# A change to a kernel

A Trainium2 kernel in raw Bass. Each change is traced through the code before it is run; then its result is given, and at the end why.

## The inputs

From the reference program:

~~~python
D_MODEL = 1024
BATCH = 1
SEQ = 512
DEPTH = 2
DEC_BATCH = 8
DEC_SEQ = 8
PAST_LEN = 4096
PAGE_SIZE = 128
POOL_WINDOWS = (2, 4, 8, 16)
POOL_GROUPS = 4
POOL_GW = D_MODEL // 16
POOL_W = POOL_GROUPS * POOL_GW
POOL_KEEP = max(POOL_WINDOWS) - 1
MLA_HEADS = 8
QK_NOPE = D_MODEL // 16
QK_ROPE = D_MODEL // 32
V_HEAD = D_MODEL // 16
Q_LORA = 3 * D_MODEL // 8
KV_LORA = D_MODEL // 4
ROPE_THETA = 10000.0
MLA_SCALE = (QK_NOPE + QK_ROPE) ** -0.5
Q_BLOCK = 128
GM_CHUNK = 128
GM_GROUPS = 4
GM_GC = D_MODEL // 16
GM_W = GM_GROUPS * GM_GC
D_FF = ((8 * D_MODEL // 3 + 255) // 256) * 256
CONV_W = 3
N_GATES = 3
IN_SIZES = (POOL_W, Q_LORA, KV_LORA, QK_ROPE, GM_W, GM_W, N_GATES * D_MODEL)
IN_COLS = sum(IN_SIZES)
IN_SPLITS = tuple(int(v) for v in np.cumsum(IN_SIZES)[:-1])
ALPHA = (2.0 * DEPTH) ** 0.25
BETA = (8.0 * DEPTH) ** -0.25
RMS_EPS = 1e-6
LN_EPS = 1e-5
kernel_name = "hybrid_pool_mla_gmlp_deepnorm_step"
~~~

The reference program's inputs, by name, type and shape:

~~~text
x_prompt: float32 [1, 512, 1024]
x_sample: float32 [8, 8, 1024]
cache_ckv: float32 [2, 320, 128, 256]
cache_kpe: float32 [2, 320, 128, 32]
state_pool: float32 [2, 8, 15, 256]
state_ffn: float32 [2, 8, 2, 5632]
page_table: int32 [8, 32]
w_in: float32 [2, 1024, 4512]
pool_w: float32 [2, 4, 64, 64]
pool_scale: float32 [2, 256]
w_pool_out: float32 [2, 256, 1024]
q_norm_g: float32 [2, 384]
w_uq: float32 [2, 384, 768]
kv_norm_g: float32 [2, 256]
w_uk: float32 [2, 256, 8, 64]
w_uv: float32 [2, 256, 8, 64]
w_mla_out: float32 [2, 512, 1024]
v_norm_g: float32 [2, 256]
v_norm_b: float32 [2, 256]
w_spatial: float32 [2, 4, 128, 128]
b_spatial: float32 [2, 4, 128]
w_gmlp_out: float32 [2, 256, 1024]
w_out: float32 [2, 1024, 1024]
ln1_g: float32 [2, 1024]
ln1_b: float32 [2, 1024]
w_up: float32 [2, 1024, 5632]
conv_w: float32 [2, 3, 5632]
conv_b: float32 [2, 5632]
w_down: float32 [2, 2816, 1024]
ln2_g: float32 [2, 1024]
ln2_b: float32 [2, 1024]
~~~

## The kernel

This version passes the check below. Parts that the changes do not touch are left out, as marked.

~~~python
from contextlib import ExitStack
import concourse.bass as bass
from concourse import mybir
F32 = mybir.dt.float32
F32R = mybir.dt.float32r
I32 = mybir.dt.int32
ALU = mybir.AluOpType
ACT = mybir.ActivationFunctionType
AX = mybir.AxisListType
P = 128
D = 1024
DT = D // P
SEQ = 512
DB, DS = 8, 8
NS = DB * DS
T = SEQ + NS
HT = T // 2
DEPTH = 2
PAGES = 32
WINDOWS = (2, 4, 8, 16)
KEEP = max(WINDOWS) - 1
HEADS, NOPE, ROPE, VH = 8, 64, 32, 64
QL, KL = 384, 256
QT, KT = QL // P, KL // P
FF = 2816
FT = FF // P
FH = FT // 2
SCALE = float((NOPE + ROPE) ** -0.5)
ALPHA = float((2.0 * DEPTH) ** 0.25)
RMS_EPS, LN_EPS = 1e-6, 1e-5
NEG = -1.0e30
KR0 = 256 + QL + KL
UV0 = KR0 + ROPE
GATE0 = UV0 + 512
EXTP = KEEP + SEQ
EXTS = KEEP + DS
EXT = EXTP + DB * EXTS
CVP, CVS = 2 + SEQ, 2 + DS
CV = CVP + DB * CVS
GP = 2
NG = PAGES // GP
NQ = 4
NU2 = DB * NG // NQ
HP = P // 2
ROPE_AT = (0, 2, 1, 3)
ROW = 2 * KL + HP
KEYS_AT = ROW
FROW = ROW + 4 * P
W_IN, W_UQ, W_MIX, W_OUT, W_FFN = 0, 12, 14, 46, 54
W_HALF = 2 * FH + DT
NW = W_FFN + 2 * W_HALF
# ... lines 52 to 57 stand in the diff
NU = 142
M_INA, M_IN, M_UQ, M_MIX, M_OUT, M_UPA = 0, 3, 9, 12, 36, 44
M_FFN, M_DOWN = (47, 62), (58, 73)
NM = 81
def _slots(u):
    if u < U_IN:
        return ((0, 0), (1, 1), (4, 2), (0, 3), (1, 0), (4, 1))[u]
    if U_IN <= u < U_IN + 2:
        return (u % 2, 2 + u % 2)
    if U_FFN[0] <= u < U_FFN[0] + 2:
        return (2 + u % 2, 2 + u % 2)
    if U_OUT <= u < U_UPA:
        return (u % 4, u % 4)
    if U_UPA <= u < U_FFN[0]:
        return ((0, 0), (1, 1), (2, 2), (3, 3), (0, 0), (1, 1))[u - U_UPA]
    if u >= U_DOWN[1]:
        n = u - U_DOWN[1]
        return ((0, 0), (1, 1), (5, 6 if n == 2 else 4), (6, 7 if n == 3 else 5))[n % 4]
    return (u % 2, u % 2)
RAW_OF = [_slots(u)[0] for u in range(NU)] * DEPTH
SPLIT_OF = [_slots(u)[1] for u in range(NU)] * DEPTH
LANDING = [RAW_OF[:u + 1].count(RAW_OF[u]) for u in range(DEPTH * NU)]
RAW_BEFORE = [max([v for v in range(u) if RAW_OF[v] == RAW_OF[u]], default=None) for u in range(DEPTH * NU)]
C_PS, C_QG, C_KG, C_VG, C_VB, C_1G, C_1B, C_2G, C_2B = 0, 2, 5, 7, 9, 11, 19, 27, 35
C_CW, C_CB = 43, 43 + 3 * 2 * FT
NPAR = C_CB + 2 * FT
N_STORES = 7
B_SP, B_WS, B_PW, B_BS, B_BD = 0, 2 * DB * KEEP, 2 * DB * KEEP + 512, 2 * DB * KEEP + 768, 2 * DB * KEEP + 1024
BRANCH_W = B_BD + 4 * NS
N_MEET = 1
CONST_COLS = [("ident", 128), ("rot", 128), ("cos", T), ("sin", T), ("triu", 128), ("cmask", 128),
              ("two_i", 64), ("bmask", 64), ("ones", 128), ("sel", 512), ("swap", 128),
              ("ramp", 32), ("invw", 2), ("maskn", 256), ("pmod", 1), ("rmask", 3)]
CONST_W = sum(n for _, n in CONST_COLS)
def build(nc, x_t, x_save, cache_wide, page_table, branch_in, w_uk, w_ukt, w_uv, state_ffn_t, params,
          w_units, consts, o_y, o_ckv, o_kpe, o_pool_p, o_pool_s, o_tail, o_gv):
    n_pool = cache_wide.shape[1] // HP
    ctx = ExitStack()
    with ctx:
        TB = T * 4
        top = [0]
# ... lines 99 to 116 left out
        X = at("X", [P, DT, T], F32, r_x)
# ... lines 118 to 120 left out
        Z = at("Z", [P, 10, T], F32, r_z)
# ... lines 122 to 137 left out
        OAC = at("OAC", [P, DB, KL], F32, r_m + 17 * TB)
# ... lines 139 to 141 left out
        RS = at("RS", [P, 3, T], F32, o); o += 3 * TB
# ... lines 143 to 154 left out
        YC = at("YC", [P, 2, T], F32, r_y + 2 * TB)
# ... lines 156 to 205 left out
        RN = at("RN", [P, T], F32, r_q + TB)
# ... lines 207 to 214 left out
        assert o <= r_z + 22528
        TAIL = at("TAIL", [P, 2 * FH, 18], F32, r_t)
        HH = at("HH", [P, FH, T], F32R, r_m)
        HL = at("HL", [P, FH, T], F32R, r_m + FH * TB)
        WS = [at(f"WS{n}", [P, UW if n in (0, 1, 5, 6) else D], F32, o) for n, o in
              enumerate((r_w, r_w + 3 * UW * 4, r_m + 16 * TB, r_m + 16 * TB + D * 4, r_t, r_q + 3 * TB, r_q + 3 * TB + UW * 4))]
        WH = [at(f"WH{n}", [P, D if n in (2, 3) else UW], F32R, o) for n, o in
              enumerate((r_w + UW * 4, r_w + 4 * UW * 4, r_y, r_q + 8192, r_z, r_z + 2 * UW * 4,
                         r_xs, r_xs + 2 * UW * 4))]
        WL = [at(f"WL{n}", [P, D if n in (2, 3) else UW], F32R, o) for n, o in
              enumerate((r_w + 2 * UW * 4, r_w + 5 * UW * 4, r_y + D * 4, r_q + 8192 + D * 4,
                         r_z + UW * 4, r_z + 3 * UW * 4, r_xs + UW * 4, r_xs + 3 * UW * 4))]
        CST = at("CST", [P, CONST_W], F32, r_c)
        PARS = at("PARS", [P, DEPTH * NPAR], F32, r_p)
        IDXS = at("IDXS", [P, 2, DB * NG], I32, r_i)
        PTB = at("PTB", [P, DB * PAGES], I32, r_z + 3 * TB)
        PTF = at("PTF", [P, 2, DB * NG], F32, r_z + 3 * TB + 1024)
        SPL = BRI[:, B_SP:B_WS].rearrange("p (i n) -> p i n", i=2)
        WSN = BRI[:, B_WS:B_PW].rearrange("p (g t) -> p g t", g=4)
        PWB = BRI[:, B_PW:B_BS].rearrange("p (i d) -> p i d", i=2)
        BDI = BRI[0:NS, B_BD:BRANCH_W].rearrange("p (g t) -> p g t", g=4)
        BSP = BRI[:, B_BS:B_BD].rearrange("p (i t) -> p i t", i=2)
        col, C = 0, {}
        for name, n in CONST_COLS:
            C[name] = CST[:, col:col + n]
            col += n
        KPZ1 = at("KPZ1", [P, SEQ], F32, r_m + 17 * TB + DB * KL * 4)
        assert DB * KL * 4 + SEQ * 4 <= 5 * TB
        KPZ = (KPF, KPZ1)
        PS = ctx.enter_context(nc.psum_tensor("PS", [P, 8, 512], F32))
        CREDIT = {
            "mm_done0": 1, "mm_done1": 1, "mm_free0": 1, "mm_free1": 1,
            "pv_mm": 3, "o_acc": 1,
            "e_free0": 1, "e_free1": 1,
        }
        S = {}
        for names in (
                "w_landed0 w_landed1 w_landed2 w_landed3 w_landed4 w_landed5 w_landed6 w_hi w_lo",
                "mm_done0 mm_done1 mm_free0 mm_free1",
                "met_pe met_act met_dve past",
                "consts params table x_in0 x_in1 x_in2 x_in3 x_in_b x_hi x_saved y_stored "
# ... lines 256 to 262 stand in the diff
                "g_landed0 g_landed1 g_landed2 g_landed3 qs_turned",
                "in_mm in_max in_exp in_turned in_pt in_pv in_set in_set_odd s_mm s_max s_exp p_turned "
                "pt_ev pv_mm o_acc cmb sw_mm cdf cex dg ol_mm ols",
                "wuk2_in pre_hi pre_lo kn_mm kn_hi kn_lo v_mm v_even v_odd",
                "a_s_mm a_max a_exp a_scaled a_turned a_pt0 a_pt1 a_pv yb_hi yb_lo",
                "xr_hi xr_lo y_hi y_lo m_sum m_hi m_lo",
                "sf_in e_prefix0 e_prefix1 e_free0 e_free1 c_ready silu h_ready h_hi h_lo",
        ):
            for name in names.split():
                S[name] = ctx.enter_context(nc.semaphore("s_" + name))
        def past(e):
            e.sem_inc(S["past"], 1)
        def raw_of(u):
            return RAW[u % 4]
        def score_bank(u):
            return 2 * (u % 2)
        def score_banks(u):
            return PS[:, score_bank(u):score_bank(u) + 2, 0:256]
        def landings(l, u):
            return (l * NU2 + u) // 4 + 1
        def prompt_unit(u):
            qt = 3 - u % 4
            return u // 4, qt, slice(qt * P, (qt + 1) * P)
        def meet(e, mine, l, k):
            e.drain().then_inc(S[mine], 1)
            for other in ("met_pe", "met_act", "met_dve"):
                e.wait_ge(S[other], l * N_MEET + k + 1)
            past(e)
        def half_of(half):
            return slice(half * HT, (half + 1) * HT)
        def param(l, c):
            return PARS[:, l * NPAR + c:l * NPAR + c + 1]
        def ln(n, half, k=DT):
            return (2 * n + half) * DT + k
        def h2(ap):
            return ap.rearrange("p (h t) -> p h t", h=2)
        def tile(tensor, i):
            return tensor[:, bass.ds(i, 1), :].rearrange("p o t -> p (o t)")
        def pair(par, rows=slice(0, P)):
            return PS[rows, 2 * par:2 * par + 2, 0:HT]
        def packed(par):
            return PS[:, 2 * par:2 * par + 2, :].rearrange("p b c -> p (b c)")[:, 512 - HT:512 + HT]
# ... lines 305 to 310 left out
        def _(sp):
# ... lines 312 to 327 left out
            for c in range(4):
                k = slice(2 * c, 2 * c + 2)
                sp.dma_start(X[:, k, 0:HT], x_t[:, k, 0:HT]).then_inc(S[f"x_in{c}"], 16)
            for l in range(DEPTH):
                for a in range(1 if l == 0 else 0, 6):
# ... lines 333 to 336 left out
                    if l == 0 and a in (3, 4):
                        k = slice(4 * (a - 3), 4 * (a - 2))
                        sp.dma_start(X[:, k, HT:T], x_t[:, k, HT:T]).then_inc(S["x_in_b"], 16)
# ... lines 340 to 350 left out
                for c in range(4):
                    k = slice(2 * c, 2 * c + 2)
                    sp.dma_start(X[:, k, :], (x_save if l else x_t)[:, k, :]).then_inc(S[f"x_in{c}"], 16)
                    if c == 1:
                        sp.wait_ge(S["a_s_mm"], (l + 1) * 16)
                        past(sp)
                        fetch(l, U_MIX + 1, W_MIX + 1, D)
                units(l, U_MIX + 2, W_MIX + 2, 30, D)
                sp.wait_ge(S["ol_mm"], (l + 1) * 2)
                past(sp)
                for u in range(16):
                    fetch(l, U_OUT + u, W_OUT + u % DT, D)
                for a in range(6):
                    fetch(l, U_UPA + a, W_FFN + 2 * UP_FIRST[a // 2] + a % 2, D)
                for m in range(2):
                    fetch(l, U_FFN[0] + m, W_FFN + m, D)
                units(l, U_FFN[0] + 2, W_FFN + 2, 2 * FH - 2, D)
                units(l, U_DOWN[0], W_FFN + 2 * FH, DT, UW)
                units(l, U_FFN[1], W_FFN + W_HALF, 2 * FH, D)
                for u in range(16):
                    fetch(l, U_DOWN[1] + u, W_FFN + W_HALF + 2 * FH + u % DT, UW)
            for half in range(2):
                for c in range(4):
                    k = slice(2 * c, 2 * c + 2)
                    sp.wait_ge(S["n_x"], ln(2 * DEPTH - 1, half, 2 * c + 2))
                    sp.dma_start(o_y[:, k, half_of(half)], X[:, k, half_of(half)]).then_inc(S["y_stored"], 16)
            sp.wait_ge(S["y_stored"], 128)
        @block.gpsimd
        def _(pool):
            for name, n in CREDIT.items():
                pool.sem_inc(S[name], n)
            def norm(l, n, m0):
                def sum_up(half, k):
                    u = 8 * half + k
                    pool.wait_ge(S[f"mm_free{u % 2}"], CREDIT[f"mm_free{u % 2}"] + l * NM + m0 + u // 2 + 1)
                    if k == 0:
                        return
                    h = half_of(half)
                    pool.tensor_tensor(XS[:, h], X[:, 0, h] if k == 1 else XS[:, h], X[:, k, h], ALU.add)
                    ins = pool.drain()
                    if k == (DT - 1, DT - 2)[half]:
                        ins.then_inc(S["n_xs"], 1)
                def sum_squares(half, k):
                    pool.wait_ge(S["n_sq"], ln(n, half, k + 1))
                    h = half_of(half)
                    pool.tensor_tensor(SS[:, h], LSQ[:, 0, h] if k == 1 else SS[:, h], LSQ[:, k, h], ALU.add)
# ... lines 397 to 402 stand in the diff
                    pool.tensor_scalar(X[:, k, h], X[:, k, h], param(l, (C_1B, C_2B)[n % 2] + k), None, ALU.add)\
                        .then_inc(S["n_x"], 1)
                last = n == 2 * DEPTH - 1
                for k in range(DT):
                    sum_up(0, k)
                for k in range(1, DT):
                    sum_squares(0, k)
                for k in range(DT - 1):
                    sum_up(1, k)
# ... lines 412 to 417 stand in the diff
                            if n % 2 == 1 and k % 4 == 3:
                                pool.wait_ge(S["n_x"], ln(n, half, k + 1))
                                ks = slice(k - 3, k + 1)
                                pool.dma_start(x_save[:, ks, half_of(half)], X[:, ks, half_of(half)])\
                                    .then_inc(S["x_saved"], 16)
            for l in range(DEPTH):
                for u in range(NU2):
                    b, j = u // 4, u % 4
                    if u == 0 and l == 0:
                        pool.wait_ge(S["mask"], 1)
                        pool.wait_ge(S["n_lo"], ln(0, 1))
                    if u == 0 and l > 0:
                        pool.wait_ge(S["x_saved"], 64 * l)
                    if u == 1:
                        pool.wait_ge(S["mm_done0"], CREDIT["mm_done0"] + l * NM + M_UQ + 2)
                        pool.wait_ge(S["w_lo"], l * NU + U_UQ + 2)
                    if u == 2:
                        for other in ("met_pe", "met_act", "met_dve"):
                            pool.wait_ge(S[other], l * N_MEET + 1)
                    if u >= 4:
                        pool.wait_ge(S["pv_mm"], CREDIT["pv_mm"] + l * NU2 + u - 3)
                    past(pool)
                    for q in range(NQ):
                        g = b * NG + NQ * j + q
                        pool.indirect_dma_start(
                            raw_of(u)[:, q, :], None, cache_wide.rearrange("l n c -> (l n) c"),
                            bass.IndirectOffsetOnAxis(ap=IDXS[:, l, g:g + 1], axis=0))\
                            .then_inc(S[f"g_landed{u % 4}"], 16)
                for n in range(4):
                    pool.wait_ge(S[f"g_landed{n}"], 16 * NQ * landings(l, NU2 - 4 + n))
                past(pool)
                norm(l, 2 * l, M_OUT)
                norm(l, 2 * l + 1, M_DOWN[1])
        @block.scalar
        def _(act):
            def copy(out, in_):
                return nc.scalar.activation(out, in_, ACT.Copy)
            def weight_hi(u, width=D):
                act.wait_ge(S[f"w_landed{RAW_OF[u]}"], LANDING[u] * WSTEP)
                copy(WH[SPLIT_OF[u]][:, 0:width], WS[RAW_OF[u]][:, 0:width]).then_inc(S["w_hi"], 1)
            def weight_hi_in_loop(par, landing, width=D):
                act.wait_ge(S[f"w_landed{par}"], landing * WSTEP)
                copy(WH[par][:, 0:width], WS[par][:, 0:width]).then_inc(S["w_hi"], 1)
            for k in range(DT):
                act.wait_ge(S[f"x_in{k // 2}"], 16)
                copy(XH[:, k, 0:HT], X[:, k, 0:HT]).then_inc(S["x_hi"], 1)
                if k in (1, 3, 7):
                    weight_hi(U_INA + (0, 1, 2)[(k + 1) // 4])
            act.dma_start(PTB[:, :], page_table.rearrange("b n -> (b n)").partition_broadcast(P))\
                .then_inc(S["table"], 16)
            act.dma_start(PARS[:, :], params.rearrange("p l n -> p (l n)")).then_inc(S["params"], 16)
            weight_hi(U_INA + 3)
            def squares(n, half, ks):
                h = half_of(half)
                for k in ks:
                    act.wait_ge(S["n_xc"], ln(n, half, k + 1))
                    nc.scalar.activation(LSQ[:, k, h], X[:, k, h], ACT.Square).then_inc(S["n_sq"], 1)
            def deviation_root(n, half):
                h = half_of(half)
                act.wait_ge(S["n_var"], 2 * n + half + 1)
                nc.scalar.activation(RN[:, h], RN[:, h], ACT.Sqrt).then_inc(S["n_std"], 1)
            def normal_hi(n, half, ks):
                h, b0 = half_of(half), (C_1B, C_2B)[n % 2]
                for k in ks:
                    if n < 0:
                        act.wait_ge(S["x_in_b"], 32)
                        copy(XH[:, k, h], X[:, k, h]).then_inc(S["x_hi"], 1)
                        continue
                    act.wait_ge(S["n_xn"], ln(n, half, k + 1))
                    if n == 2 * DEPTH - 1:
                        nc.scalar.activation(X[:, k, h], X[:, k, h], ACT.Identity,
                                             bias=param(n // 2, b0 + k)).then_inc(S["n_x"], 1)
                    else:
                        nc.scalar.activation(XH[:, k, h], X[:, k, h], ACT.Identity,
                                             bias=param(n // 2, b0 + k)).then_inc(S["n_hi"], 1)
            def half_passes(l, n, u0, m0, width):
                for u in range(16):
                    act.wait_ge(S[f"mm_done{u % 2}"], CREDIT[f"mm_done{u % 2}"] + l * NM + m0 + u // 2 + 1)
                    nxt = l * NU + u0 + u + 4
                    if nxt < DEPTH * NU:
                        if u == 15:
                            act.wait_ge(S["w_lo"], l * NU + u0 + 16)
                        if n % 2 == 1 and u == 2:
                            act.wait_ge(S["h_lo"], (l + 1) * 2 * FH)
                        weight_hi(nxt, width if u < 12 else D)
                    if u == 7:
                        squares(n, 0, (0, 1))
                    if u == 8:
                        squares(n, 0, (2, 3, 4))
                    if u == 9:
                        squares(n, 0, (5, 6, 7))
                        nc.scalar.preload_act_table(ACT.Sqrt)
                    if u == 10:
                        deviation_root(n, 0)
                    if u >= 12:
                        normal_hi(n, 0, (2 * (u - 12), 2 * (u - 12) + 1))
            def first_halves(l, n, u0, m0, u1, evict):
                def done(a):
                    act.wait_ge(S[f"mm_done{a % 2}"], CREDIT[f"mm_done{a % 2}"] + l * NM + m0 + a // 2 + 1)
                if n >= 0:
                    squares(n, 1, (0, 1, 2, 3))
                done(0)
                weight_hi(l * NU + u0 + 4)
                evict(0)
                if n >= 0:
                    squares(n, 1, (4, 5, 6, 7))
                    nc.scalar.preload_act_table(ACT.Sqrt)
                done(1)
                weight_hi(l * NU + u0 + 5)
                evict(1)
                done(2)
                evict(2)
                weight_hi(l * NU + u1)
# ... lines 531 to 542 left out
            for l in range(DEPTH):
                z_of = (8, 9, 0, 1, 2, None, None, 3, 4, 5, 6, 7)
                def first_half(a):
                    copy(Z[:, z_of[IN_FIRST[a]], 0:HT], PS[:, 2 * (a % 2), 0:HT]).then_inc(S["z_ev"], 1)
                    act.wait_ge(S["z_ev"], l * 16 + a + 1)
                    act.sem_inc(S[f"mm_free{a % 2}"], 1)
# ... lines 549 to 556 left out
                act.wait_ge(S["n_lo"], ln(2 * l, 1))
# ... lines 558 to 562 left out
                for m in range(12):
                    if m == 11:
                        act.wait_ge(S["q_lat"], l * 3 + 3)
# ... lines 566 to 573 left out
                    if m < 11:
                        weight_hi(l * NU + U_IN + m + 2, D if m < 10 else QT * 384)
                        if z_of[m] is not None:
                            evict(m)
                            act.wait_ge(S["z_ev"], l * 16 + 6 + (m + 1 if m < 5 else m - 1))
                            act.sem_inc(S[f"mm_free{m % 2}"], 1)
# ... lines 580 to 584 left out
                    if m == 4:
                        nc.scalar.activation(SQ[:, :, :], Z[:, 0:3, :], ACT.Square).then_inc(S["q_sq"], 1)
                    if m == 5:
                        act.wait_ge(S["v_var"], l + 1)
                        nc.scalar.activation(RS[:, 2, :], RS[:, 2, :], ACT.Sqrt).then_inc(S["v_std"], 1)
                        act.wait_ge(S["q_var"], l + 1)
                        nc.scalar.activation(RS[:, 0, :], RS[:, 0, :], ACT.Sqrt).then_inc(S["q_std"], 1)
                    if m == 6:
                        act.wait_ge(S["v_scaled"], l + 1)
                        for i in range(2):
                            ins = nc.scalar.activation(Z[:, 8 + i, :], Z[:, 8 + i, :], ACT.Identity,
                                                       bias=param(l, C_VB + i),
                                                       scale=param(l, C_VG + i))
                        ins.then_inc(S["v_norm"], 1)
# ... lines 599 to 606 left out
                    if m == 8:
                        nc.scalar.activation(SQV[:, :, :], Z[:, 3:5, :], ACT.Square).then_inc(S["kv_sq"], 1)
                    if m == 9:
                        act.wait_ge(S["kv_var"], l + 1)
                        nc.scalar.activation(RS[:, 1, :], RS[:, 1, :], ACT.Sqrt).then_inc(S["kv_std"], 1)
                    if m == 10:
# ... lines 613 to 618 left out
                        nc.scalar.activation(h2(YA[:, 0, :]), pair(3), ACT.Copy, scale=param(l, C_PS))\
# ... lines 620 to 622 left out
                act.sem_inc(S["mm_free1"], 1)
# ... lines 624 to 628 left out
                def rope_tile(u, par, count):
# ... lines 630 to 632 left out
                    act.sem_inc(S[f"mm_free{par}"], 1)
# ... lines 634 to 636 left out
                act.wait_ge(S["kv_lat"], l + 1)
# ... lines 638 to 656 left out
                nc.scalar.activation(h2(YA[:, 1, :]), pair(2), ACT.Copy, scale=param(l, C_PS + 1))\
# ... lines 658 to 668 left out
                for ct in range(KT):
                    dst = QSF[:, ct, :].rearrange("p (b i e t) -> p i e b t", b=DB, i=4, e=2)[:, :, 0, :, :]
                    ins = copy(dst, PS[:, 4, ct * 256:(ct + 1) * 256].rearrange("p (i b t) -> p i b t", i=4, b=DB))
                ins.then_inc(S["qs_even"], 1)
# ... lines 673 to 688 left out
                for e in range(2):
                    half = slice(64 * e, 64 * e + 64)
                    ins = copy(OAC[half, 4 + e:7 + e:2, :], PS[half, 6, :].rearrange("p (t c) -> p t c", t=2))
                ins.then_inc(S["in_set_odd"], 1)
# ... lines 693 to 745 left out
                def rows_hi(k):
                    act.wait_ge(S[f"x_in{k // 2}"], 16 * (l + 2))
                    copy(XH[:, k, :], X[:, k, :]).then_inc(S["xr_hi"], 1)
# ... lines 749 to 830 left out
                for hf in range(2):
                    first = 2 * len(UP_FIRST) if hf == 0 else 0
                    for j in range(first):
                        up_tile(hf, j, D, UP_FIRST.index(j) if j in UP_FIRST else None)
# ... lines 835 to 853 left out
        def _(pe):
# ... lines 855 to 858 left out
            def halves(ks, halves_of, w, xh, xl, out, last, begin=None):
                for k in ks:
                    if begin:
                        begin(k)
                    for part in range(2):
                        for half in halves_of:
                            for x in (xh, xl) if part == 0 else (xh,):
                                mm = pe.matmul(out(half), w(part, k), x(k)[:, half_of(half)],
# ... lines 867 to 890 left out
            def feature_sum(n, half, l, m0):
                h = half_of(half)
                pe.wait_ge(S["n_xs"], 2 * n + half + 1)
                mm = pe.matmul(PS[:, 4 + half, 0:HT], C["ones"], XS[:, h], start=True, stop=(half == 0))
                if half == 1:
                    pe.wait_ge(S["mm_free1"], CREDIT["mm_free1"] + l * NM + m0 + 8)
                    mm = pe.matmul(PS[:, 4 + half, 0:HT], C["ones"], X[:, DT - 1, h], start=False, stop=True)
                mm.then_inc(S["n_sum"], 1)
            def square_sum(n, half):
                h = half_of(half)
                pe.wait_ge(S["n_sqs"], 2 * n + half + 1)
                mm = pe.matmul(PS[:, 6 + half, 0:HT], C["ones"], SS[:, h], start=True, stop=(half == 0))
                if half == 1:
                    pe.wait_ge(S["n_sq"], ln(n, half))
# ... lines 905 to 907 left out
            def square_sum_by_tile(n, half):
                for k in range(DT):
                    pe.wait_ge(S["n_sq"], ln(n, half, k + 1))
                    mm = pe.matmul(PS[:, 6 + half, 0:HT], C["ones"], LSQ[:, k, half_of(half)],
# ... lines 912 to 926 left out
            def first_halves(l, n, u0, m0, ended, at0=0):
                for a in range(6):
                    among = {0: (4, lambda: feature_sum(n, 1, *ended)), 3: (0, lambda: square_sum(n, 1))}.get(a) if n >= 0 else None
                    tile_of(l, u0 + a, SPLIT_OF[u0 + a], m0 + a // 2, a % 2, DT, of(XH), of(XL),
                            parts="n_lo" if a == 0 else None, before=ln(n + 1, 0, 0), at0=at0, only=(0,), among=among)
            ident = C["ident"]
            for l in range(DEPTH):
                first_halves(l, 2 * l - 1, U_INA, M_INA, (l - 1, M_DOWN[1]))
                for m in range(12):
                    tile_of(l, U_IN + m, SPLIT_OF[U_IN + m], M_IN + m // 2, m % 2, DT, of(XH), of(XL),
                            parts="n_lo" if m == 0 else None, before=ln(2 * l, 1, 0), only=(1,) if m in IN_FIRST else (0, 1))
# ... lines 938 to 945 left out
                    if m == 5:
                        pe.wait_ge(S["q_sq"], l + 1)
                        sum_over_features(4, [SQ[:, k, :] for k in range(3)]).then_inc(S["q_ss"], 1)
                    if m == 7:
                        pe.wait_ge(S["v_norm"], l + 1)
                        pe.wait_ge(S["q_var"], l + 1)
# ... lines 952 to 973 left out
                    if m == 9:
                        pe.wait_ge(S["kv_sq"], l + 1)
                        pe.wait_ge(S["yc_bias"], l + 1)
                        sum_over_features(6, [SQV[:, k, :] for k in range(2)]).then_inc(S["kv_ss"], 1)
                    if m == 10:
# ... lines 979 to 984 left out
                        pe.wait_ge(S["kv_var"], l + 1)
# ... lines 986 to 1216 left out
                first_halves(l, 2 * l, U_UPA, M_UPA, (l, M_OUT), 512 - HT)
                for hf in range(2):
                    first = 2 * len(UP_FIRST) if hf == 0 else 0
                    for j in range(first):
                        for par in range(2):
                            tile_of(l, U_FFN[0] + 2 * j + par, SPLIT_OF[U_FFN[0] + 2 * j + par], M_FFN[0] + j, par, DT, of(XH), of(XL),
                                    parts="n_lo" if j == par == 0 else None, before=ln(2 * l + 1, 1, 0), at0=512 - HT,
                                    only=(1,) if j in UP_FIRST else (0, 1))
                    with pe.Fori(first, FH) as j:
                        for par in range(2):
                            tile_of(l, U_FFN[hf] + 2 * j + par, par, M_FFN[hf] + j, par, DT, of(XH), of(XL), at0=512 - HT)
                    if hf == 0:
                        with pe.Fori(0, DT // 2) as i:
                            for par in range(2):
                                tile_of(l, U_DOWN[0] + 2 * i + par, par, M_DOWN[0] + i, par,
                                        FH, of(HH), of(HL), parts="h_lo", before=l * 2 * FH)
                    else:
                        half_passes(l, 2 * l + 1, U_DOWN[1], M_DOWN[1], FH, of(HH), of(HL), "h_lo", (l * 2 + 1) * FH)
            feature_sum(2 * DEPTH - 1, 1, DEPTH - 1, M_DOWN[1])
            square_sum_by_tile(2 * DEPTH - 1, 1)
        @block.vector
        def _(dve):
            def lo(out, x, hi):
                return dve.tensor_tensor(out, x, hi.bitcast(F32), ALU.subtract)
            def weight_lo(u, width=D):
                dve.wait_ge(S["w_hi"], u + 1)
                lo(WL[SPLIT_OF[u]][:, 0:width], WS[RAW_OF[u]][:, 0:width], WH[SPLIT_OF[u]][:, 0:width])\
                    .then_inc(S["w_lo"], 1)
            def weight_lo_in_loop(u, par, width=D):
                dve.wait_ge(S["w_hi"], u + 1)
                lo(WL[par][:, 0:width], WS[par][:, 0:width], WH[par][:, 0:width]).then_inc(S["w_lo"], 1)
            def centre(n, half, ks):
                h = half_of(half)
                for k in ks:
                    dve.wait_ge(S["n_sum"], 2 * n + half + 1)
                    dve.scalar_tensor_tensor(out=X[:, k, h], in0=PS[:, 4 + half, 0:HT], scalar=-1.0 / D,
                                             in1=X[:, k, h], op0=ALU.mult, op1=ALU.add).then_inc(S["n_xc"], 1)
            def variance(n, half):
                dve.wait_ge(S["n_ss"], 2 * n + half + 1)
                dve.tensor_scalar(RN[:, half_of(half)], PS[:, 6 + half, 0:HT], 1.0 / D, LN_EPS, ALU.mult, ALU.add)\
                    .then_inc(S["n_var"], 1)
# ... lines 1258 to 1266 stand in the diff
                                         in1=RN[:, h], op0=ALU.mult, op1=ALU.mult).then_inc(S["n_xn"], 1)
            def normal_lo(n, half, k):
                if n == 2 * DEPTH - 1:
                    return
                if n < 0:
                    split_in(half, k)
                    return
                h = half_of(half)
                dve.wait_ge(S["n_hi"], ln(n, half, k + 1))
                dve.scalar_tensor_tensor(out=XL[:, k, h], in0=X[:, k, h], scalar=param(n // 2, (C_1B, C_2B)[n % 2] + k),
                                         in1=XH[:, k, h].bitcast(F32), op0=ALU.add, op1=ALU.subtract).then_inc(S["n_lo"], 1)
            def half_passes(l, n, u0, m0, width, residual):
                for u in range(16):
                    par, half, k = u % 2, u // 8, u % 8
                    dve.wait_ge(S[f"mm_done{par}"], CREDIT[f"mm_done{par}"] + l * NM + m0 + u // 2 + 1)
                    x = X[:, k, half_of(half)]
                    dve.scalar_tensor_tensor(out=x, in0=x, scalar=residual, in1=PS[:, 2 * par + half, 0:HT],
                                             op0=ALU.mult, op1=ALU.add).then_inc(S[f"mm_free{par}"], 1)
                    if u == 11:
                        inverse_root(n, 0)
                    if u >= 12:
                        scaled(n, 0, 2 * (u - 12))
                        scaled(n, 0, 2 * (u - 12) + 1)
                    if u == 8:
                        centre(n, 0, (2, 3))
                    if u == 9:
                        centre(n, 0, (5, 6))
                    nxt = l * NU + u0 + u + 4
                    if nxt < DEPTH * NU:
                        weight_lo(nxt, width if u < 12 else D)
                    if u == 7:
                        centre(n, 0, (0, 1))
                    if u == 8:
                        centre(n, 0, (4,))
                    if u == 9:
                        centre(n, 0, (7,))
                    if u == 10:
                        variance(n, 0)
                    if u >= 12:
                        normal_lo(n, 0, 2 * (u - 12))
                        normal_lo(n, 0, 2 * (u - 12) + 1)
# ... lines 1308 to 1333 left out
            def split_in(half, k):
                h = half_of(half)
                dve.wait_ge(S["x_hi"], 8 * half + k + 1)
                lo(XL[:, k, h], X[:, k, h], XH[:, k, h]).then_inc(S["n_lo"], 1)
# ... lines 1338 to 1342 left out
            def page_rows():
# ... lines 1344 to 1348 left out
                dve.drain()
                for ll in range(1, -1, -1):
                    dve.tensor_scalar(PTF[:, ll, :], PTF[:, 0, :], float(HP), C["pmod"], ALU.mult, ALU.add)
                    dve.drain()
                dve.tensor_scalar(PTF[:, 1, :], PTF[:, 1, :], float(n_pool * HP), None, ALU.add)
                dve.drain()
                dve.tensor_copy(IDXS[:, :, :], PTF[:, :, :])
                dve.wait_ge(S["params"], 16)
            for l in range(DEPTH):
                first_halves(l, 2 * l - 1, U_INA, U_IN)
                def branch_set_up():
# ... lines 1360 to 1366 left out
                    dve.tensor_tensor(WST[:, :, :], WSN, C["triu"].rearrange("p (o t) -> p o t", o=1).to_broadcast([P, 4, P]),
                                      ALU.mult)
                    dve.tensor_tensor(BDW[:, :, :], BDI, C["bmask"][0:NS, :].rearrange("p (o c) -> p o c", o=1)
                                      .to_broadcast([NS, 4, NS]), ALU.mult).then_inc(S["mask"], 1)
# ... lines 1371 to 1376 left out
                def mean_square(k, bank, n, eps, sem):
                    dve.tensor_scalar(h2(RS[:, k, :]), pair(bank), 1.0 / n, eps, ALU.mult, ALU.add).then_inc(S[sem], 1)
                def inverse(k):
                    dve.reciprocal(RS[:, k, :], RS[:, k, :])
                    dve.drain()
                def deviation(i):
                    for e, src in ((0, T1), (1, T2)):
                        half = slice(64 * e, 64 * e + 64)
                        inv = C["invw"][half, i:i + 1]
                        dve.scalar_tensor_tensor(out=DD[half, i, 0:SEQ], in0=src[half, i, KEEP:EXTP], scalar=inv,
                                                 in1=EX[half, i, KEEP:EXTP], op0=ALU.mult, op1=ALU.subtract)
                        ins = dve.scalar_tensor_tensor(
# ... lines 1389 to 1391 left out
                            op0=ALU.mult, op1=ALU.subtract)
                    ins.then_inc(S["dd"], 1)
                for m in range(11):
# ... lines 1395 to 1398 left out
                    if m == 2:
                        dve.wait_ge(S["v_sum"], l + 1)
                        for i in range(2):
                            ins = dve.scalar_tensor_tensor(out=h2(Z[:, 8 + i, :]), in0=pair(2), scalar=-1.0 / 256,
                                                           in1=h2(Z[:, 8 + i, :]), op0=ALU.mult, op1=ALU.add)
                        ins.then_inc(S["v_centred"], 1)
# ... lines 1405 to 1407 left out
                    if m == 5:
                        dve.wait_ge(S["mm_done1"], CREDIT["mm_done1"] + l * NM + M_IN + 3)
                        pool_tile(0, 1)
                        dve.wait_ge(S["q_ss"], l + 1)
                        mean_square(0, 2, QL, RMS_EPS, "q_var")
                        dve.wait_ge(S["v_std"], l + 1)
                        inverse(2)
                        for i in range(2):
                            ins = dve.tensor_tensor(Z[:, 8 + i, :], Z[:, 8 + i, :], RS[:, 2, :], ALU.mult)
                        ins.then_inc(S["v_scaled"], 1)
                    if m == 6:
                        dve.wait_ge(S["mm_done0"], CREDIT["mm_done0"] + l * NM + M_IN + 4)
                        pool_tile(1, 0)
                        dve.wait_ge(S["q_std"], l + 1)
                        inverse(0)
                    if m == 7:
                        for k in range(QT):
                            dve.scalar_tensor_tensor(out=Z[:, k, :], in0=Z[:, k, :], scalar=param(l, C_QG + k),
                                                     in1=RS[:, 0, :], op0=ALU.mult, op1=ALU.mult).then_inc(S["q_lat"], 1)
                        dve.tensor_tensor(T1[:, :, 1:EXT], EX[:, :, 1:EXT], EX[:, :, 0:EXT - 1], ALU.add)
                        dve.drain()
                        dve.tensor_tensor(T2[:, :, 3:EXT], T1[:, :, 3:EXT], T1[:, :, 1:EXT - 2], ALU.add)
                        dve.drain()
                    if m == 8:
                        dve.tensor_tensor(T1[:, 1, 7:EXT], T2[:, 1, 7:EXT], T2[:, 1, 3:EXT - 4], ALU.add)
                        dve.drain()
                        dve.tensor_tensor(T2[64:P, 1, 15:EXT], T1[64:P, 1, 15:EXT], T1[64:P, 1, 7:EXT - 8], ALU.add)
                        dve.drain()
                        for i in range(2):
                            for e, src in ((0, T1), (1, T2)):
                                half = slice(64 * e, 64 * e + 64)
                                dve.tensor_tensor(src[half, i, KEEP:KEEP + 16], src[half, i, KEEP:KEEP + 16],
                                                  C["ramp"][half, 16 * i:16 * i + 16], ALU.mult)
                        dve.drain()
# ... lines 1442 to 1444 left out
                        for i in range(2):
# ... lines 1446 to 1449 left out
                            ins = dve.tensor_tensor(YC[:, i, SEQ:T].rearrange("p (b t) -> p b t", t=DS),
                                                    PS[:, 6, i * NS:(i + 1) * NS].rearrange("p (b t) -> p b t", t=DS),
                                                    bias[:, :, 0:DS].to_broadcast([P, DB, DS]), ALU.add)
                        ins.then_inc(S["yc_bias"], 1)
                    if m == 9:
                        dve.drain()
                        for i in range(2):
                            ins = dve.tensor_copy(T1[:, i, 0:DB * KEEP].rearrange("p (b k) -> p b k", b=DB),
                                                  seqs(EX[:, i, EXTP:EXT], EXTS)[:, :, DS:EXTS])
                        ins.then_inc(S["tl"], 1)
                        dve.wait_ge(S["kv_ss"], l + 1)
                        mean_square(1, 3, KL, RMS_EPS, "kv_var")
                        dve.wait_ge(S["kv_std"], l + 1)
                        inverse(1)
                        for k in range(KT):
                            ins = dve.scalar_tensor_tensor(out=Z[:, 3 + k, :], in0=Z[:, 3 + k, :],
                                                           scalar=param(l, C_KG + k),
                                                           in1=RS[:, 1, :], op0=ALU.mult, op1=ALU.mult)
                        ins.then_inc(S["kv_lat"], 1)
# ... lines 1469 to 1476 left out
                def rope_query(u):
                    dve.wait_ge(S["rq_mm"], l * 2 + u + 1)
                    dve.tensor_tensor(h2(ROT[:, u, :]), pair(3), h2(C["sin"]), ALU.mult).then_inc(S["rq_ev"], 1)
                    dve.tensor_tensor(QPE[:, u, :], QR[:, u, :], C["cos"], ALU.mult)
                    dve.drain()
# ... lines 1482 to 1484 left out
                dve.tensor_tensor(h2(ROT[:, 2, :]), pair(2), h2(C["sin"]), ALU.mult).then_inc(S["rot_read"], 1)
                dve.tensor_tensor(Z[:, 5, :], Z[:, 5, :], C["cos"], ALU.mult)
                dve.drain()
# ... lines 1488 to 1492 left out
                dve.tensor_tensor(YC[:, :, :], YC[:, :, :], Z[:, 6:8, :], ALU.mult).then_inc(S["yc"], 1)
# ... lines 1494 to 1508 left out
                for ct in range(KT):
                    dst = QSF[:, ct, :].rearrange("p (b i e t) -> p i e b t", b=DB, i=4, e=2)[:, :, 1, :, :]
                    ins = dve.tensor_copy(dst, PS[:, 5, ct * 256:(ct + 1) * 256].rearrange("p (i b t) -> p i b t", i=4, b=DB))
                ins.then_inc(S["qs_odd"], 1)
# ... lines 1513 to 1519 left out
                for j in range(2):
                    dve.tensor_scalar(QSP[j][:, :].rearrange("p (b h t) -> p h b t", b=DB, h=HEADS),
                                      PS[:, 3, :].rearrange("p (h b t) -> p h b t", b=DB, h=HEADS),
                                      C["rmask"][:, j:j + 1], None, ALU.mult)
# ... lines 1524 to 1528 left out
                dve.drain()
                for t in range(4):
                    out = PS[:, 7, t * NS:(t + 1) * NS]
                    dve.tensor_scalar(out, out, -SCALE, None, ALU.mult, ALU.min,
                                      accum_out=MXI[:, t:t + 1]).then_inc(S["in_max"], 1)
                dve.drain()
# ... lines 1535 to 1547 left out
                dve.drain().then_inc(S["in_set"], 1)
# ... lines 1549 to 1551 left out
                def maximum(u):
# ... lines 1553 to 1555 left out
                    dve.tensor_scalar(s0, s0, -SCALE, NMX[:, b, j:j + 1], ALU.mult, ALU.min,
                                      accum_out=NMX[:, b, j + 1:j + 2]).then_inc(S["s_max"], 1)
                def accumulate(u):
# ... lines 1559 to 1565 left out
                    dve.scalar_tensor_tensor(out=LR[:, b:b + 1], in0=LR[:, b:b + 1], scalar=al, in1=SU[:, b, j:j + 1],
                                             op0=ALU.mult, op1=ALU.add)
                    dve.scalar_tensor_tensor(out=OAC[:, b, :], in0=OAC[:, b, :], scalar=al, in1=PS[:, 7, 0:KL],
                                             op0=ALU.mult, op1=ALU.add).then_inc(S["o_acc"], 1)
                def maxima(v):
# ... lines 1571 to 1574 left out
                    dve.drain()
                    dve.tensor_reduce(MAX[:, 0, v, :], PS[:, 4:6, 0:n], AX.X, ALU.max)
                    dve.drain()
                    dve.tensor_scalar(MAX[:, 1, v, :], MAX[:, 0, v, :], -SCALE, None, ALU.mult)\
                        .then_inc(S["a_max"], 1)
                def scale(v):
                    n = prompt_unit(v)[2].stop
                    for e in range(2):
# ... lines 1583 to 1585 left out
                        dve.drain()
                        dve.tensor_scalar(pp, pp, SUM[:, 1, v, e:e + 1], None, ALU.mult).then_inc(S["a_scaled"], 1)
# ... lines 1588 to 1614 left out
                def rows_lo(k):
                    dve.wait_ge(S["xr_hi"], l * DT + k + 1)
                    lo(XL[:, k, :], X[:, k, :], XH[:, k, :]).then_inc(S["xr_lo"], 1)
# ... lines 1618 to 1622 left out
                dve.drain()
# ... lines 1624 to 1633 left out
                def merge_weights():
# ... lines 1635 to 1638 left out
                    dve.drain()
# ... lines 1640 to 1642 left out
                    dve.tensor_tensor(CDF[:, 0, :], CEX[:, 0, :], CMB[:, 1, :], ALU.mult)
                    dve.tensor_tensor(CDF[:, 1, :], CEX[:, 1, :], swapped[:, 1, :], ALU.mult)
                    dve.drain()
                    dve.tensor_tensor(CWT[:, 1, :], CDF[:, 0, :], CDF[:, 1, :], ALU.add)
                    dve.drain()
                    dve.reciprocal(CWT[:, 1, :], CWT[:, 1, :])
                    dve.drain()
                    dve.tensor_tensor(CWT[:, 0, :], CWT[:, 1, :], CEX[:, 0, :], ALU.mult)
                    dve.drain()
                    dve.tensor_tensor(DG[:, :, :], C["two_i"].rearrange("p (o q) -> p o q", o=1).to_broadcast([P, DB, NS]),
                                      CWT[:, 0, :].rearrange("p (b o) -> p b o", o=1).to_broadcast([P, DB, NS]), ALU.mult)\
# ... lines 1654 to 1662 left out
                def mix_tile(i, first=False):
# ... lines 1664 to 1672 left out
                    dve.drain()
                    dve.wait_ge(S["mm_done1"], CREDIT["mm_done1"] + m + 2)
                    dve.wait_ge(S["mm_free0"], CREDIT["mm_free0"] + m + 1)
                    dve.tensor_tensor(h2(MX[:, :]), pair(1), h2(SIG[:, 0, :]), ALU.mult)\
# ... lines 1677 to 1679 left out
                    dve.tensor_tensor(h2(MT[:, :]), pair(0), h2(SIG[:, 1, :]), ALU.mult)\
                        .then_inc(S["mm_free0"], 1)
                    dve.drain()
                    dve.tensor_tensor(MX[:, :], MX[:, :], MT[:, :], ALU.add)
                    dve.drain()
                    dve.wait_ge(S["mm_done1"], CREDIT["mm_done1"] + m + 3)
                    dve.tensor_tensor(h2(MT[:, :]), pair(1), h2(SIG[:, 2, :]), ALU.mult)\
                        .then_inc(S["mm_free1"], 1)
                    weight_lo_in_loop(u + 5, 1)
                    dve.drain()
# ... lines 1690 to 1701 left out
                def up_tile(hf, j, width, halved=False, last=False):
                    n0 = (l * 2 + hf) * FH + j
                    u0 = l * NU + U_FFN[hf] + 2 * j
                    for par in range(2):
# ... lines 1706 to 1713 left out
                        dve.tensor_scalar(cc, e[:, 2:CV], tap(2), PARS[:, bass.ds(l * NPAR + C_CB + c, 1)],
                                          ALU.mult, ALU.add)
                        dve.tensor_copy(TAIL[:, bass.ds(par * FH + j, 1), 0:2]
                                        .rearrange("p o k -> p (o k)"), e[:, SEQ:CVP])
                        dve.drain()
                        if halved:
                            weight_lo_in_loop(u0 + 2 + par, par, width)
                        dve.scalar_tensor_tensor(out=cc, in0=e[:, 1:CV - 1], scalar=tap(1), in1=cc,
                                                 op0=ALU.mult, op1=ALU.add)
# ... lines 1723 to 1725 left out
                        dve.drain()
                        dve.scalar_tensor_tensor(out=cc, in0=e[:, 0:CV - 2], scalar=tap(0), in1=cc,
                                                 op0=ALU.mult, op1=ALU.add).then_inc(S[f"e_free{par}"], 1)
                        if par == 0:
                            dve.drain().then_inc(S["c_ready"], 1)
                            if not halved:
                                weight_lo_in_loop(u0 + 2, 0, width)
                    dve.drain()
                    dve.wait_ge(S["silu"], n0 + 1)
                    dve.tensor_tensor(HX[:, 0:SEQ], SL[:, 0:SEQ], CC[:, 1, 0:SEQ], ALU.mult)
                    dve.tensor_tensor(HX[:, SEQ:T].rearrange("p (b t) -> p b t", b=DB),
                                      seqs(SL[:, CVP:CV], CVS)[:, :, 0:DS],
                                      seqs(CC[:, 1, CVP:CV], CVS)[:, :, 0:DS], ALU.mult)\
# ... lines 1739 to 1744 left out
                for hf in range(2):
# ... lines 1746 to 1754 left out
                    if hf == 0:
                        dve.wait_ge(S["n_x"], ln(2 * l, 1))
                        for m in range(DT):
                            par = m % 2
                            dve.wait_ge(S[f"mm_done{par}"], CREDIT[f"mm_done{par}"] + l * NM + M_DOWN[0] + m // 2 + 1)
                            x = X[:, m, :]
                            dve.scalar_tensor_tensor(out=h2(x), in0=h2(x), scalar=ALPHA, in1=pair(par),
                                                     op0=ALU.mult, op1=ALU.add).then_inc(S[f"mm_free{par}"], 1)
                            weight_lo(l * NU + U_DOWN[0] + m + 2, UW if m < DT - 2 else D)
                        dve.drain()
# ... lines 1765 to 1774 left out
def _constants():
# ... lines 1776 to 1786 left out
    half = ROPE // 2
# ... lines 1788 to 1795 left out
    for r in range(4):
        c["sel"][:, r * P:(r + 1) * P] = p[:, None] == 32 * ROPE_AT.index(r) + p[None, :] % 32
# ... lines 1798 to 1909 left out
~~~

## The check

Each version is built for the chip and then run in the instruction-level simulator with its race detector on. The run must end, and the outputs must be finite and agree with the reference within bounds. A version can fail by a data race, a semaphore race, a deadlock, NaN or inf, wrong values, a read of memory that it has not written, or a refusal by the build. The simulator fills memory that was never written with NaN and refuses most reads of bytes that still belong to an earlier tile. The race detector takes semaphore waits and drains, with what follows from them, as order. Queue order serves between TensorE's matmuls and transposes, except in the row-tile case below; on another engine it does not order a compute instruction's write after an earlier compute instruction's read, whatever the distance. It also counts as data races, when nothing orders them, two engines on one PSUM bank and 32-partition quadrant, reads included; two matmuls from different row tiles of one tiling mode into one bank and quadrant; and two Pool instructions in which different Q7 cores both read or both write the same 16 partitions, the cores being counted from each operand's start partition. A wait on an engine's compute instruction covers its earlier compute instructions. Most reads of SBUF or PSUM bytes last written under another tensor's name are refused, padding included.

## Change 1, to the kernel above

~~~diff
--- before.py
+++ after.py
@@ -52,6 +52,7 @@
 UW = FH * P
 WSTEP = 128
 IN_FIRST = (0, 1, 2, 3, 4, 10)
+POOL_ROWS = (5, 6, 7)
 UP_FIRST = (0, 2, 4)
 U_INA, U_IN, U_UQ, U_MIX, U_OUT, U_UPA = 0, 6, 18, 20, 52, 68
 U_FFN, U_DOWN = (74, 104), (96, 126)
@@ -256,7 +257,7 @@
                 "stored",
                 "n_xs n_sum n_xc n_sq n_sqs n_ss n_var n_std n_xn n_x n_hi n_lo",
                 "br_in z_ev v_sum v_centred v_sq v_ss v_var v_std v_scaled v_norm v_turned vt",
-                "q_sq q_ss q_var q_std kv_sq kv_ss kv_var kv_std q_lat kv_lat",
+                "n_rn n_xp q_sq q_ss q_var q_std kv_sq kv_ss kv_var kv_std q_lat kv_lat",
                 "mask dd ya_mm ya tl sp_mm yc_bias yc",
                 "wuk_in wuv_in cq_hi cq_lo ck_hi ck_lo kr_rot rot_read kpe qn_hi qr rq_mm rq_ev qpe vn_mm "
                 "qs_mm qs_even qs_odd qsp_mm",
@@ -397,6 +398,11 @@
                     ins = pool.drain()
                     if k == (DT - 1, DT - 3)[half]:
                         ins.then_inc(S["n_sqs"], 1)
+                def scale_rows(k):
+                    h = half_of(1)
+                    pool.tensor_scalar(X[:, k, h], X[:, k, h], param(l, (C_1G, C_2G)[n % 2] + k), None, ALU.mult)
+                    pool.drain()
+                    pool.tensor_tensor(X[:, k, h], X[:, k, h], RN[:, h], ALU.mult).then_inc(S["n_xp"], 1)
                 def add_bias(half, k):
                     pool.wait_ge(S["n_lo"], ln(n + 1, half, k + 1))
                     h = half_of(half)
@@ -412,6 +418,9 @@
                 if not last:
                     for k in range(1, DT - 2):
                         sum_squares(1, k)
+                    pool.wait_ge(S["n_rn"], n + 1)
+                    for k in POOL_ROWS:
+                        scale_rows(k)
                     for half in range(2):
                         for k in range(DT):
                             add_bias(half, k)
@@ -1258,9 +1267,15 @@
             def inverse_root(n, half):
                 dve.wait_ge(S["n_std"], 2 * n + half + 1)
                 dve.reciprocal(RN[:, half_of(half)], RN[:, half_of(half)])
-                dve.drain()
+                ins = dve.drain()
+                if half == 1 and n < 2 * DEPTH - 1:
+                    ins.then_inc(S["n_rn"], 1)
             def scaled(n, half, k):
                 if n < 0:
+                    return
+                if half == 1 and n < 2 * DEPTH - 1 and k in POOL_ROWS:
+                    dve.wait_ge(S["n_xp"], n * len(POOL_ROWS) + POOL_ROWS.index(k) + 1)
+                    dve.sem_inc(S["n_xn"], 1)
                     return
                 h = half_of(half)
                 dve.scalar_tensor_tensor(out=X[:, k, h], in0=X[:, k, h], scalar=param(n // 2, (C_1G, C_2G)[n % 2] + k),
~~~

### Trace

1. The diff, hunk by hunk.
- Constants: `POOL_ROWS = (5, 6, 7)`.
- Semaphores: `n_rn` and `n_xp` are added.
- Pool `norm`: `scale_rows(k)` multiplies X[:, k, half 1] by the gain, drains, multiplies by RN[:, half 1], and increments `n_xp`.
- Pool `norm`, not last: one wait on `n_rn` at n + 1, then rows 5, 6 and 7, placed between `sum_squares(1, ...)` and `add_bias`.
- Vector `inverse_root`: its drain increments `n_rn` when half is 1 and n < 3.
- Vector `scaled`: for half 1, n < 3 and k in 5..7, it waits on `n_xp`, then does a bare `dve.sem_inc(S["n_xn"], 1)`.

2. Counts of `n_rn`. The increments come at half 1 for n = 0, 1, 2. The Pool waits are for 1, 2, 3, and n = 3 is skipped on both sides. The caller for half 1 is in the left-out part of the Vector `first_halves`. The printed ScalarE and TensorE versions guard n = -1 with `n >= 0`, and a `half_passes` call only covers half 0. No mismatch shows.

3. Counts of `n_xp`. Three increments come per norm. For n = 0 the waits are 1, 2, 3; for n = 1 they are 4, 5, 6; for n = 2 they are 7, 8, 9. The formula `n * 3 + index + 1` gives these. Pool alone increments it, in row order 5, 6, 7, so it matches.

4. Does Pool write X[:, 5..7, half 1] too early? Its writes follow `n_rn`, which follows the Vector drain and so every `centre` write. The drain follows `n_std`, incremented by the ScalarE Sqrt after all `squares(n, 1, ...)` reads of X. TensorE's read of X[:, 7, half 1] in `feature_sum` precedes `n_sum`, on which `centre` waits. Those accesses are ordered.

5. Within `scale_rows`, the second operation reads what the first wrote. Both use all 128 partitions from start partition 0, so each Q7 core keeps its own partitions, and `pool.drain()` stands between them. All operands are SBUF, so PSUM is not touched. The form with a per-partition `param` already appears in `add_bias`. The product order is x times gain, then times RN, as in `scaled`; the values agree.

6. RN: could the next norm's `variance` overwrite it while Pool reads? The next write of RN is by Vector after `scaled(n, 1, 7)`, which waited on the third `n_xp` of the norm. Pool's reads are covered by that wait.

7. Deadlock: Pool now holds `add_bias(0, ...)` until `n_rn`. To reach `n_rn`, `square_sum(n, 1)` needs `n_sqs`, incremented at k = 5 in `sum_squares(1, ...)`, which Pool issues before the new wait. No printed waiter on the path to `n_rn` requires `n_x` of half 0 in this norm: `squares` waits `n_xc`, `deviation_root` waits `n_var`, and `variance` waits `n_ss`. After `n_rn`, Pool needs nothing more for rows 5..7. No cycle is visible.

8. `add_bias(1, k)` writes the same rows again. It waits `n_lo` of k, which follows `n_hi`, then `n_xn`, then `n_xp` for rows 5..7, so both the write and ScalarE's read are earlier.

9. `n_xn` now has two kinds of increment. Rows 0..4 use `.then_inc(S["n_xn"], 1)` on a VectorE engine instruction, which fires at its completion. Rows 5..7 use `dve.sem_inc`, a sequencer operation. The Trainium skill's PSUM page states that the sequencer waits only for earlier instructions to be dispatched, so a trailing semaphore operation is not a completion signal.

10. Hand run for n = 0, half 1, where ln(0, 1, 0) = 8. Rows 0..3 bring `n_xn` to 12. Row 4's instruction should bring 13, and ScalarE `normal_hi` for k = 4 waits for 13. Vector then handles k = 5: wait `n_xp` >= 1, then `sem_inc`. Pool's row 5 depends only on `n_rn`, which fires before `scaled(0, 1, 0)` runs, so `n_xp` = 1 says nothing about row 4. With row 4 still in flight, the sequencer's increment can make 13. ScalarE then reads X[:, 4, half 1] beside Vector's write. The wait for 13 can be met by either increment.

11. Can something close this between `scaled(4)` and `scaled(5)`? A `normal_lo(n, 1, 4)` placed there would, since it waits `n_hi` of k = 4, which itself follows row 4's `n_xn`. The order of calls for half 1 is in left-out lines. The printed `half_passes` issues `scaled` for 2j and 2j + 1 back to back, then both `normal_lo`. With that pairing, rows 4 and 5 are neighbours with no own-completion wait between them. A `weight_lo` between them waits `w_hi`, which does not cover row 4 either.

12. Comparison with another bare increment: `first_half` on ScalarE does `copy(...).then_inc(S["z_ev"], 1)`, then `act.wait_ge(S["z_ev"], ...)`, then `act.sem_inc(S[f"mm_free{a % 2}"], 1)`. There the engine's own completion is waited for before the increment. In the new `scaled`, the wait is on Pool's work only.

13. Rows 5, 6 and 7 among themselves: each increment is by the same sequencer after its own `n_xp` wait, so 14, 15 and 16 are in order once row 4 has counted. In the next norm, rows 0.. follow `normal_lo` waits of row 7, so nothing carries over.

14. Weighing. Counts, RN lifetime, X ordering, legality and progress all close. What remains is the mixed increment of `n_xn` at the boundary between row 4 and row 5: the value 13 can be met by a sequencer increment that is not ordered with the completing instruction. The reservation is the unprinted call order. The forecast is a semaphore race on `n_xn`, with the data race on X[:, 4] as its consequence.

Verdict before the run: it fails with a semaphore race (chance of passing: 30 in 100).

### Result

The version failed with a semaphore race.

~~~text
SemaphoreRace: Activation (I-2993) waits for semaphore $137 s_n_xn >= 13, which can be met by DVE (I-16096) (incremented it to 13) and also by DVE (I-16100) (incremented it to 14): on hardware the wait may pass after either.
~~~

## Trying a fix

Step 10 found this fault: Activation I-2993 waits for `n_xn` >= 13; DVE I-16096 is likely row 4's completion increment, and I-16100 likely row 5's bare `dve.sem_inc`, counted to 14 but not ordered after I-16096. The increment must first wait for the preceding row's count.

~~~diff
--- before.py
+++ after.py
@@ -1276,4 +1276,5 @@
                 if half == 1 and n < 2 * DEPTH - 1 and k in POOL_ROWS:
                     dve.wait_ge(S["n_xp"], n * len(POOL_ROWS) + POOL_ROWS.index(k) + 1)
+                    dve.wait_ge(S["n_xn"], ln(n, half, k))
                     dve.sem_inc(S["n_xn"], 1)
                     return
~~~

For n = 0 and k = 5, `ln(0, 1, 5)` is 13, so the bare increment to 14 follows row 4's completion, the increment that ScalarE's wait counted. Rows 6 and 7 wait for 14 and 15, which Vector has already supplied in program order, so no cycle appears. Later norms add 16 on both sides. The remaining risk is a second race in the left-out half 1 order or in Pool's new X writes; steps 4, 6 and 8 argue against it. Chance of passing: 88 in 100.

The patched version passed the check.

The run confirms that waiting for the preceding `n_xn` count before each bare increment closes the reported race and that no second fault shows in the simulator; the patched version was not run on a chip. The patch cures the fault and keeps Pool's rows. It gives up Vector's freedom to pass row 4 before that row completes. A `dve.drain()` before `dve.sem_inc` is another place to mend, untested. The row numbers given to the two DVE instructions rest on left-out call order.

## Why change 1 failed

A bare increment that a `>=` wait did not count is safe when it is ordered after that wait, or after the increments that the wait counted. The message shows that row 5's increment is ordered after neither. The Trainium skill's PSUM page gives the reason that program order does not help: a sequencer-only increment waits for dispatch of earlier instructions, not completion. Before the change, each `n_xn` increment was attached to its scaling instruction.

On a chip, ScalarE could therefore read row 4 half written; how often is not run.

The trace in hindsight. The forecast was right, and by the real cause. Steps 9 and 10 decide the case and hold: one separates engine-attached increments from the sequencer's, and the other computes the wait value. Step 11 rested on the left-out call order of the VectorE `first_halves`, taken from the printed `half_passes`. The result settles that doubt: nothing there orders row 4's completion, or ScalarE's wait for 13, before row 5's increment. Step 6's cover for RN stays in the patched version, where VectorE still waits on `n_xp`. The added wait orders row 5's increment after row 4's, so the data race on X[:, 4] that step 14 names as a consequence is gone there too.

To carry over. When part of a counted series moves to another engine and a bare `sem_inc` keeps the old count going, check that it is ordered after the previous engine instruction's own completion increment, or after the wait that counts that increment; a wait on the other engine's work gives neither order unless that work itself follows one of them.
